# A change to a kernel

A Trainium2 kernel in raw Bass. Each change is traced through the code before it is run; then its result is given, and at the end why.

## The inputs

From the reference program:

~~~python
D_MODEL = 1024
BATCH = 1
SEQ = 256
DEPTH = 1
ATTN_HEAD_DIM = 64
ATTN_Q_HEADS = 16
ATTN_KV_HEADS = 2
ATTN_GROUP = ATTN_Q_HEADS // ATTN_KV_HEADS
ATTN_WIDTH = ATTN_Q_HEADS * ATTN_HEAD_DIM
ATTN_KV_WIDTH = ATTN_KV_HEADS * ATTN_HEAD_DIM
WINDOW = 128
ATTN_BLOCK = 128
HGRN_EXPAND = 128
HGRN_HEADS = D_MODEL // HGRN_EXPAND
HGRN_K = HGRN_EXPAND
HGRN_V = D_MODEL // HGRN_HEADS
HGRN_KEY_WIDTH = HGRN_HEADS * HGRN_K
HGRN_WIDTH = HGRN_HEADS * HGRN_V
CHUNK = 64
FFN_HIDDEN = -(-(8 * D_MODEL) // (3 * 256)) * 256
EPS = 1e-6
NEG_INF = -1e30
IN_SPLITS = (ATTN_WIDTH, ATTN_KV_WIDTH, ATTN_KV_WIDTH,
             HGRN_KEY_WIDTH, HGRN_KEY_WIDTH, HGRN_WIDTH, HGRN_WIDTH,
             D_MODEL, D_MODEL)
IN_WIDTH = sum(IN_SPLITS)
D_MIX = D_MODEL
SSD_WIDTH = D_MIX // 2
ATTN_WIDTH_2 = D_MIX - SSD_WIDTH
SSD_HEAD_DIM = 64
SSD_HEADS = SSD_WIDTH // SSD_HEAD_DIM
SSD_GROUPS = 2
SSD_HPG = SSD_HEADS // SSD_GROUPS
SSD_STATE = 128
SSD_CONV = 4
SSD_CHUNK = CHUNK
def setup_inputs(seed=0):
    out = dict(first_inputs(seed))
    for name, value in second_inputs(seed + 1).items():
        if name != "x":
            out[name + "_2"] = value
    return out
def setup_inputs(seed=0):
    import zlib
    import numpy as np
    out = dict(_drawn_inputs(seed))
    spreads = {}
    factors = {'b_in': 5.032,
     'attn_sinks': 8.0,
     'hgrn_lb_logits': 8.0,
     'hgrn_norm_g': 3.268,
     'norm_mix_w_2': 2.731,
     'ssd_conv_b_2': 8.0,
     'ssd_norm_w_2': 3.632,
     'norm_ffn_w_2': 3.052,
     'd_skip_2': 21.665}
    for name, (base, spread) in spreads.items():
        noise = np.random.default_rng([zlib.crc32(name.encode()), seed]).standard_normal(out[name].shape)
        drawn = base * np.exp(spread * noise) if base else spread * noise
        out[name] = __import__('jax').numpy.asarray(drawn.astype(out[name].dtype))
    for name, factor in factors.items():
        out[name] = (out[name] * factor).astype(out[name].dtype)
    return out
~~~

## The kernel

This version passes the check below. Parts that the changes do not touch are left out, as marked.

~~~python
from contextlib import ExitStack
import concourse.bass as bass
from concourse import mybir
F32 = mybir.dt.float32
F32R = mybir.dt.float32r
BF16 = mybir.dt.bfloat16
U32 = mybir.dt.uint32
ACT = mybir.ActivationFunctionType
ALU = mybir.AluOpType
AX_X = mybir.AxisListType.X
P = 128
D = 1024
KD = D // P
T = 256
TB = T // P
DH = 64
C = 64
FF = 2816
KF = FF // P
EPS = 1e-6
NEG = -1e30
NRAW, NHL = 4, 3
AHEAD = NHL - 1
KP = 4
W = 512
PAR = {}
NPAR = 0
# ... lines 28 to 33 left out
def cm_tiles(n=4):
    return [("cm", m, m * P) for m in range(n)]
def tm_tiles(off, width):
    return [("tm", 2 + j, off, width, j) for j in range(TB)]
def group(weights, segments, tiles, evac, operand, kblocks=KD, kbase=0):
    parts = [(k, min(KP, kblocks - k)) for k in range(0, kblocks, KP)]
    return dict(w=weights, seg=segments, tiles=tiles, evac=evac, act=operand, parts=parts, kbase=kbase)
GROUPS = {}
# ... lines 42 to 52 left out
NF = FF // 256
# ... lines 54 to 57 left out
    GROUPS[_name] = group("w_in_2", [(_c, W)], cm_tiles(), "AAAA", "P1")
GROUPS["v2"] = group("w_in_2", [(2568, W)], tm_tiles(0, W), "DD", "P1")
UNITS = [(1, 0, 0, 8, 1), (1, 0, 8, 8, 1), (1, 1, 0, 4, 2), (1, 1, 4, 4, 2), (1, 1, 8, 4, 2), (1, 1, 12, 4, 2),
         (2, 0, 0, 8, 1), (2, 1, 0, 4, 2), (2, 1, 4, 4, 2)]
NU1 = 6
WITH_ADA = [(_n, _i) for _n in ("q0", "q1") for _i in range(2)]
# ... lines 64 to 67 left out
def timeline():
# ... lines 69 to 71 left out
    def gemm(name, *after):
        parts = len(GROUPS[name]["parts"])
        for i in range(parts):
            tl.append(("panel", name, i))
            tl.extend(later)
            later.clear()
            if (name, i) in WITH_ADA:
                j = next(ada)
                tl.append(("ada", j))
                if j % 2:
                    later.append(("ada_sum", j // 2))
            if i == parts - 1:
                tl.append(("evac", name))
                if name.rstrip("0123456789") in ("f", "u", "xs", "bc"):
                    later.append(("tail", name))
            if i < len(after):
                tl.extend(after[i])
    def X(u):
        return [("pv", u - 1)] * (u > 0) + [("scores", u)] * (u < NU1)
    def Y(u):
        return [("pt", u)] * (u < NU1) + [("yT", u - 1)] * (u > 0)
# ... lines 93 to 110 left out
    gemm("bh1", [], [("merge",)])
# ... lines 112 to 118 left out
    gemm("xs")
# ... lines 120 to 131 left out
def build(nc, IN, out):
    TL = timeline()
    panels = [(e[1], e[2]) for e in TL if e[0] == "panel"]
    PIDX = {p: i for i, p in enumerate(panels)}
# ... lines 136 to 141 left out
    SIDX = {s: i for i, s in enumerate(stream)}
    slot_loads, landed = [0] * NRAW, []
    for i, (kind, q) in enumerate(stream):
        slot_loads[i % NRAW] += 16 * (len(GROUPS[panels[q][0]]["seg"]) if kind == "w" else 1)
        landed.append(slot_loads[i % NRAW])
    with ExitStack() as ctx:
        on = Signals()
        on.a_exp = ctx.enter_context(nc.semaphore("a_exp"))
        on.abc_psum = ctx.enter_context(nc.semaphore("abc_psum"))
        on.ada_done = ctx.enter_context(nc.semaphore("ada_done"))
        on.ada_psum = ctx.enter_context(nc.semaphore("ada_psum"))
        on.adt = ctx.enter_context(nc.semaphore("adt"))
        on.bcast = ctx.enter_context(nc.semaphore("bcast"))
        on.bm_psum = ctx.enter_context(nc.semaphore("bm_psum"))
        on.cb = ctx.enter_context(nc.semaphore("cb"))
        on.cb_psum = ctx.enter_context(nc.semaphore("cb_psum"))
        on.consts = ctx.enter_context(nc.semaphore("consts"))
        on.conv0 = ctx.enter_context(nc.semaphore("conv0"))
        on.conv_done = ctx.enter_context(nc.semaphore("conv_done"))
        on.dsink = ctx.enter_context(nc.semaphore("dsink"))
        on.dt_abs = ctx.enter_context(nc.semaphore("dt_abs"))
        on.dt_e = ctx.enter_context(nc.semaphore("dt_e"))
        on.dt_ln = ctx.enter_context(nc.semaphore("dt_ln"))
        on.dt_psum = ctx.enter_context(nc.semaphore("dt_psum"))
        on.dtw_hi = ctx.enter_context(nc.semaphore("dtw_hi"))
        on.dtw_lo = ctx.enter_context(nc.semaphore("dtw_lo"))
        on.dve_step = ctx.enter_context(nc.semaphore("dve_step"))
        on.esink = ctx.enter_context(nc.semaphore("esink"))
        on.evac_act = ctx.enter_context(nc.semaphore("evac_act"))
        on.evac_dve = ctx.enter_context(nc.semaphore("evac_dve"))
        on.ext_done = ctx.enter_context(nc.semaphore("ext_done"))
        on.ext_out = ctx.enter_context(nc.semaphore("ext_out"))
        on.g_done = ctx.enter_context(nc.semaphore("g_done"))
        on.hE1 = ctx.enter_context(nc.semaphore("hE1"))
        on.hE2 = ctx.enter_context(nc.semaphore("hE2"))
        on.hE3 = ctx.enter_context(nc.semaphore("hE3"))
        on.hE4 = ctx.enter_context(nc.semaphore("hE4"))
        on.hE5 = ctx.enter_context(nc.semaphore("hE5"))
        on.hKk = ctx.enter_context(nc.semaphore("hKk"))
        on.hKp = ctx.enter_context(nc.semaphore("hKp"))
        on.hQp = ctx.enter_context(nc.semaphore("hQp"))
        on.hQq = ctx.enter_context(nc.semaphore("hQq"))
        on.hS = ctx.enter_context(nc.semaphore("hS"))
        on.h_final = ctx.enter_context(nc.semaphore("h_final"))
        on.hat = ctx.enter_context(nc.semaphore("hat"))
        on.hat_psum = ctx.enter_context(nc.semaphore("hat_psum"))
        on.hb_done = ctx.enter_context(nc.semaphore("hb_done"))
        on.hdl = ctx.enter_context(nc.semaphore("hdl"))
        on.hdm = ctx.enter_context(nc.semaphore("hdm"))
        on.hf_log = ctx.enter_context(nc.semaphore("hf_log"))
        on.hfin = ctx.enter_context(nc.semaphore("hfin"))
        on.hk_done = ctx.enter_context(nc.semaphore("hk_done"))
        on.hkt = ctx.enter_context(nc.semaphore("hkt"))
        on.hkt_psum = ctx.enter_context(nc.semaphore("hkt_psum"))
        on.hkv_psum = ctx.enter_context(nc.semaphore("hkv_psum"))
        on.hq_done = ctx.enter_context(nc.semaphore("hq_done"))
        on.hs_done = ctx.enter_context(nc.semaphore("hs_done"))
        on.hsh = ctx.enter_context(nc.semaphore("hsh"))
        on.in_R2 = ctx.enter_context(nc.semaphore("in_R2"))
        on.in_brow = ctx.enter_context(nc.semaphore("in_brow"))
        on.in_dtw = ctx.enter_context(nc.semaphore("in_dtw"))
        on.in_par = ctx.enter_context(nc.semaphore("in_par"))
        on.in_rel = ctx.enter_context(nc.semaphore("in_rel"))
        on.in_x = [ctx.enter_context(nc.semaphore(f"in_x{b}")) for b in range(4)]
        on.k2_half = ctx.enter_context(nc.semaphore("k2_half"))
        on.kz = ctx.enter_context(nc.semaphore("kz"))
        on.kz_zero = ctx.enter_context(nc.semaphore("kz_zero"))
        on.lb_diff = ctx.enter_context(nc.semaphore("lb_diff"))
        on.lb_sig = ctx.enter_context(nc.semaphore("lb_sig"))
        on.c_silu = ctx.enter_context(nc.semaphore("c_silu"))
        on.merged = ctx.enter_context(nc.semaphore("merged"))
        on.mh = ctx.enter_context(nc.semaphore("mh"))
        on.mixed = ctx.enter_context(nc.semaphore("mixed"))
        on.negb = ctx.enter_context(nc.semaphore("negb"))
        on.negmax = ctx.enter_context(nc.semaphore("negmax"))
        on.o_bcast = ctx.enter_context(nc.semaphore("o_bcast"))
        on.o_copy = ctx.enter_context(nc.semaphore("o_copy"))
        on.o_psum = ctx.enter_context(nc.semaphore("o_psum"))
        on.o_rt = ctx.enter_context(nc.semaphore("o_rt"))
        on.o_rd = ctx.enter_context(nc.semaphore("o_rd"))
        on.o_sq = ctx.enter_context(nc.semaphore("o_sq"))
        on.oss_psum = ctx.enter_context(nc.semaphore("oss_psum"))
        on.ot_done = ctx.enter_context(nc.semaphore("ot_done"))
        on.ot_psum = ctx.enter_context(nc.semaphore("ot_psum"))
        on.out_done = ctx.enter_context(nc.semaphore("out_done"))
        on.out_part = ctx.enter_context(nc.semaphore("out_part"))
        on.panel_done = ctx.enter_context(nc.semaphore("panel_done"))
        on.pool_step = ctx.enter_context(nc.semaphore("pool_step"))
        on.probs = ctx.enter_context(nc.semaphore("probs"))
        on.probs_part = ctx.enter_context(nc.semaphore("probs_part"))
        on.pt_done = ctx.enter_context(nc.semaphore("pt_done"))
        on.pt_part = ctx.enter_context(nc.semaphore("pt_part"))
        on.pt_psum = ctx.enter_context(nc.semaphore("pt_psum"))
        on.pv_done = ctx.enter_context(nc.semaphore("pv_done"))
        on.pv_psum = ctx.enter_context(nc.semaphore("pv_psum"))
        on.act_fetch = ctx.enter_context(nc.semaphore("act_fetch"))
        on.hg_done = ctx.enter_context(nc.semaphore("hg_done"))
        on.sq2_done = ctx.enter_context(nc.semaphore("sq2_done"))
        on.ms2_done = ctx.enter_context(nc.semaphore("ms2_done"))
        on.rt2_done = ctx.enter_context(nc.semaphore("rt2_done"))
        on.rd2_done = ctx.enter_context(nc.semaphore("rd2_done"))
        on.rt_done = ctx.enter_context(nc.semaphore("rt_done"))
        on.rd_done = ctx.enter_context(nc.semaphore("rd_done"))
        on.scores_done = ctx.enter_context(nc.semaphore("scores_done"))
        on.seg = ctx.enter_context(nc.semaphore("seg"))
        on.seg_exp = ctx.enter_context(nc.semaphore("seg_exp"))
        on.sig_part = ctx.enter_context(nc.semaphore("sig_part"))
        on.snh = ctx.enter_context(nc.semaphore("snh"))
        on.snorm_done = ctx.enter_context(nc.semaphore("snorm_done"))
        on.sq_done = ctx.enter_context(nc.semaphore("sq_done"))
        on.ss_done = ctx.enter_context(nc.semaphore("ss_done"))
        on.stored = ctx.enter_context(nc.semaphore("stored"))
        on.sy = ctx.enter_context(nc.semaphore("sy"))
        on.sy_psum = ctx.enter_context(nc.semaphore("sy_psum"))
        on.tile_done = ctx.enter_context(nc.semaphore("tile_done"))
        on.tmp_done = ctx.enter_context(nc.semaphore("tmp_done"))
        on.u_ready = ctx.enter_context(nc.semaphore("u_ready"))
        on.u_silu = ctx.enter_context(nc.semaphore("u_silu"))
        on.uconv0 = ctx.enter_context(nc.semaphore("uconv0"))
        on.uconv_done = ctx.enter_context(nc.semaphore("uconv_done"))
        on.uh_done = ctx.enter_context(nc.semaphore("uh_done"))
        on.ur_zero = ctx.enter_context(nc.semaphore("ur_zero"))
        on.w_hi = ctx.enter_context(nc.semaphore("w_hi"))
        on.w_lo = ctx.enter_context(nc.semaphore("w_lo"))
        on.x_done = ctx.enter_context(nc.semaphore("x_done"))
        on.x_psum = ctx.enter_context(nc.semaphore("x_psum"))
        on.xc_done = ctx.enter_context(nc.semaphore("xc_done"))
        on.xd = ctx.enter_context(nc.semaphore("xd"))
        on.xd_psum = ctx.enter_context(nc.semaphore("xd_psum"))
        on.xr_zero = ctx.enter_context(nc.semaphore("xr_zero"))
        on.yT_done = ctx.enter_context(nc.semaphore("yT_done"))
        on.yT_psum = ctx.enter_context(nc.semaphore("yT_psum"))
        on.yTh = ctx.enter_context(nc.semaphore("yTh"))
        on.yrt = ctx.enter_context(nc.semaphore("yrt"))
        on.yrd = ctx.enter_context(nc.semaphore("yrd"))
        on.ybcast = ctx.enter_context(nc.semaphore("ybcast"))
        on.ysq = ctx.enter_context(nc.semaphore("ysq"))
        on.yss = ctx.enter_context(nc.semaphore("yss"))
        on.ytmp = ctx.enter_context(nc.semaphore("ytmp"))
        on.yz = ctx.enter_context(nc.semaphore("yz"))
        on.z_silu = ctx.enter_context(nc.semaphore("z_silu"))
        on.z_ready = ctx.enter_context(nc.semaphore("z_ready"))
        on.zh_done = ctx.enter_context(nc.semaphore("zh_done"))
        on.zt_done = ctx.enter_context(nc.semaphore("zt_done"))
        on.raw = [ctx.enter_context(nc.semaphore(f"raw{i}")) for i in range(NRAW)]
        TILE, USED, EV = {}, {}, {}
        tiles = plain = 0
        ev = {"A": 0, "D": 0}
        for name, part in panels:
            g = GROUPS[name]
            if part == len(g["parts"]) - 1:
                for m in range(len(g["tiles"])):
# ... lines 294 to 302 left out
        for name, part in panels:
            if part == 0:
                for m, t in enumerate(GROUPS[name]["tiles"]):
                    if t[1] in last:
                        BANKFREE[name, m] = last[t[1]]
                for m, t in enumerate(GROUPS[name]["tiles"]):
                    last[t[1]] = EV[name, m]
        def sb(name, shape, dt=F32):
            return ctx.enter_context(nc.sbuf_tensor(name, shape, dt))
# ... lines 312 to 314 left out
        p1H = sb("p1H", [P, KD, T], F32R)
        p1L = sb("p1L", [P, KD, T], F32R)
        hT = sb("hT", [P, KD, T])
        SCRK = 70
        arena = sb("arena", [P, (16 + SCRK) * 256])
        base = nc.sbuf_base - (16 + SCRK) * 1024
        def at(name, kb, shape, dt):
            return nc.alloc_sbuf_tensor_at(name, shape, dt, offset=base + kb * 1024)
        pyH = at("pyH", 0, [P, KD, T], F32R)
        pyL = at("pyL", 8, [P, KD, T], F32R)
        zH = at("zH", 0, [P, KF, T], F32R)
        zL = at("zL", 22, [P, KF, T], F32R)
        def scr(kb, *dims):
            n = 1
            for d in dims:
                n *= d
            v = arena[:, int((16 + kb) * 256):int((16 + kb) * 256) + n]
            if len(dims) == 1:
                return v
            names = "abc"[:len(dims)]
            return v.rearrange(f"p ({' '.join(names)}) -> p {' '.join(names)}", **dict(zip(names[1:], dims[1:])))
        xtok = scr(12, TB, D)
        vrow, dtw, ext = scr(10, P), scr(10.5, KD, 8), scr(40, 384)[0:8]
        SQ, TMP, SQ2, HG = scr(44, KD, T), scr(52, KD, T), scr(28, KD, T), scr(36, KD, T)
        aQ, aK, aKZ, aV = scr(0, KD, T), scr(8, T), scr(66, 4, T), scr(9, TB, P)
        PR, PT, YT = scr(12, 8, P), scr(16, 8, P), scr(20, 512)
        hQp, hKp, hAT, hKT, hS = scr(0, 4, T), scr(4, 4, T), scr(8, 8, P), scr(12, TB, 512), scr(16, 3, 512)
        GA, GB = scr(22, KD, T), scr(30, KD, T)
# ... lines 343 to 345 left out
        XC, XR = scr(0, 8, T), scr(8, 4, T + 3)
        SG, CB, XD = scr(22, 4, 384), scr(28, 384), scr(30, TB, 512)
        sY, sZ, sT = scr(34, 4, T), scr(38, 4, T), scr(42, 4, T)
        q2, k2z, v2, R2 = scr(46, 4, T), scr(50, 8, T), scr(58, TB, 512), scr(62, 8, T)
        TG, ZT = scr(60, 2, T), scr(62, 2, T)
        UR, UC = scr(30, 4, T + 2), scr(36, 4, T)
        OT, OUT = scr(0, KD, T), scr(8, TB, D)
# ... lines 353 to 358 left out
        UT = sb("UT", [P, P], BF16)
        reset = sb("reset", [P, T], BF16)
        R0, R1, R2a, oR0, oR1 = (sb(n, [P, w]) for n, w in (("R0", TB), ("R1", TB), ("R2a", TB), ("oR0", 8), ("oR1", 8)))
        fetch, fetch2 = sb("fetch", [P, 1]), sb("fetch2", [P, 1])
        acc = sb("acc", [P, W])
        brow = sb("brow", [P, D])
        eps, negb = sb("eps", [P, 1]), sb("negb", [P, 58])
# ... lines 366 to 368 left out
        RM, NM, DS, ES, SU, RD = (sb(n, [P, 2, 8]) for n in ("RM", "NM", "DS", "ES", "SU", "RD"))
        E5 = sb("E5", [P, 4, 4])
        dtH, dtL = sb("dtH", [P, KD, 8], F32R), sb("dtL", [P, KD, 8], F32R)
        DT, DR, DA, DE, ADT = (sb(n, [P, TB, 8]) for n in ("DT", "DR", "DA", "DE", "ADT"))
        nega, Bs = sb("nega", [P, 8]), sb("Bs", [P, 6, 8])
        ext_dram = nc.dram_tensor("ext_dram", (8, 384), F32).ap()
        ps = ctx.enter_context(nc.psum_tensor("ps", [P, 8, 512], F32))
        ss, ss2 = ps[:, 4:6, 0], ps[:, 6:8, 0]
        rb = ps[:, 6, 256:512]
        rb2 = ps[:, 7, 256:512]
        yss, yrb = ps[:, 2:4, 256], ps[:, 3, 256:512]
        adaps = ps[:, 7, 0:4]
        sc45 = ps[:, 4:6, :].rearrange("p b n -> p (b n)")
        pt67 = ps[:, 6:8, :].rearrange("p b n -> p (b n)")
        def pc(name, i=0, n=1):
            return par[:, PAR[name][0] + i:PAR[name][0] + i + n]
        FIRST_USE = ("q0", "ba0", "bh0", "out0", "f0", "down0", "xs", "oo0", "u0", "dd0")
        OPND = {"P1": (p1H, p1L), "PY": (pyH, pyL), "Z": (zH, zL)}
        def operand_ready(name, k):
            if name[:3] == "out":
                return on.merged, 1
            if name[:2] == "ba":
                return on.yT_done, NU1
            if name[:2] == "bh":
                return on.hs_done, k // 4 + 1
            if name[:2] == "oo":
                return (on.snorm_done, 1) if k < 4 else (on.yT_done, 9)
            if name[:4] == "down":
                return on.z_ready, k // 2 + 1
            if name[:2] == "dd":
                return on.z_ready, NF + k // 2 + 1
            return on.u_ready, 8 * ("q0", "f0", "xs", "u0").index(name) + k + 1
        def h_ready(n, k):
            if n == 0:
                return on.x_done, k + 1
            return EV[f"{('out', 'down', 'oo', 'dd')[n - 1]}{k // 4}", k % 4]
        block = ctx.enter_context(nc.Block())
        @block.sync
        def _(sp):
# ... lines 408 to 412 left out
            for i, (kind, q) in enumerate(stream):
# ... lines 414 to 438 left out
                if kind == "w" and panels[q] == ("xs", 1):
# ... lines 440 to 447 left out
        def _(pool):
            steps = [0]
            def step(ins):
                steps[0] += 1
                ins.then_inc(on.pool_step, 1)
                pool.wait_ge(on.pool_step, steps[0])
            def select(t, cond, fill, op=ALU.is_ge):
                base_, mult, stp = cond
                step(pool.affine_select(out=t, in_=t, compare_op=op, fill=fill, base=base_,
                                        pattern=[[stp, t.shape[-1]]], channel_multiplier=mult))
# ... lines 458 to 490 left out
        def _(act):
            def split_hi(q):
                i = SIDX["w", q]
                nk = GROUPS[panels[q][0]]["parts"][panels[q][1]][1]
                wd = sum(w for _, w in GROUPS[panels[q][0]]["seg"])
                act.wait_ge(on.raw[i % NRAW], landed[i])
                if q >= NHL:
                    act.wait_ge(*USED[q - NHL])
                nc.scalar.activation(wH[:, q % NHL, 0:nk, 0:wd], raw[:, i % NRAW, 0:nk, 0:wd], ACT.Copy).then_inc(on.w_hi, 1)
# ... lines 500 to 529 left out
                def each(dst, f, **kw):
                    for m, t in enumerate(GROUPS[name]["tiles"]):
                        if GROUPS[name]["evac"][m] == "A":
                            act.wait_ge(on.tile_done, TILE[name, m])
                            bias = {a: b(m) if callable(b) else b for a, b in kw.items()}
                            nc.scalar.activation(dst(m), ps[:, t[1], 0:T], f, **bias).then_inc(on.evac_act, 1)
# ... lines 536 to 622 left out
            for e in TL:
# ... lines 624 to 679 left out
                elif k == "hA":
                    s = e[1]
                    act.wait_ge(on.hkt_psum, s + 1)
                    for j in range(TB):
                        nc.scalar.activation(hKT[:, j], ps[:, 5 + j, :], ACT.Copy).then_inc(on.hkt, 1)
                elif k == "hC":
                    s = e[1]
                    for j in range(TB):
                        act.wait_ge(on.o_psum, 2 * s + j + 1)
                        v = ps[:, 4 + 3 * j, :].rearrange("p (h n) -> p h n", h=4)
                        nc.scalar.activation(T1[:, :, j * P:(j + 1) * P], v, ACT.Copy).then_inc(on.o_copy, 1)
                        nc.scalar.activation(T2[:, :, j * P:(j + 1) * P], v, ACT.Square).then_inc(on.o_sq, 1)
                elif k == "hD":
                    s = e[1]
                    act.wait_ge(on.oss_psum, s + 1)
                    nc.scalar.activation(oR0[:], ps[:, 5, 0:8], ACT.Sqrt, scale=1.0 / P,
                                         bias=eps[:, 0:1]).then_inc(on.o_rt, 1)
                elif k == "hsplit":
                    s = e[1]
                    act.wait_ge(on.hfin, s + 1)
                    act.wait_ge(*USED[PIDX["ba1", 1]])
                    nc.scalar.activation(pyH[:, 4 * s:4 * s + 4], YF0 if s == 0 else T1, ACT.Copy).then_inc(on.hsh, 1)
                elif k == "merge":
                    act.wait_ge(on.mixed, 8)
                    nc.scalar.activation(p1H[:], GA, ACT.Copy).then_inc(on.mh, 1)
# ... lines 705 to 712 left out
                elif k == "snorm":
                    act.wait_ge(on.yz, 1)
                    nc.scalar.activation(sT, sY, ACT.Square).then_inc(on.ysq, 1)
                    act.wait_ge(on.yss, 1)
                    nc.scalar.activation(R0[:], yss, ACT.Sqrt, scale=1.0 / 512, bias=eps[:, 0:1]).then_inc(on.yrt, 1)
                    act.wait_ge(on.ytmp, 1)
                    nc.scalar.activation(pyH[:, 0:4], sY, ACT.Copy).then_inc(on.snh, 1)
                elif k == "store":
                    for j in range(TB):
                        for b in range(2):
                            act.wait_ge(on.ot_psum, 2 * j + b + 1)
                            nc.scalar.activation(OUT[:, j, b * 512:(b + 1) * 512], ps[:, 4 + 2 * j + b, :], ACT.Copy).then_inc(on.out_done if b else on.out_part, 1)
        @block.vector
        def _(dve):
            v = nc.vector
            steps = [0]
            def step(ins):
                steps[0] += 1
                ins.then_inc(on.dve_step, 1)
                dve.wait_ge(on.dve_step, steps[0])
            def tt(o, a, b, op):
                return v.tensor_tensor(o, a, b, op)
            def stt(o, a, s, b, op0, op1):
                return v.scalar_tensor_tensor(out=o, in0=a, scalar=s, in1=b, op0=op0, op1=op1)
            def split_lo(q):
                i = SIDX["w", q]
                nk = GROUPS[panels[q][0]]["parts"][panels[q][1]][1]
                wd = sum(w for _, w in GROUPS[panels[q][0]]["seg"])
                dve.wait_ge(on.w_hi, q + 1)
                tt(wL[:, q % NHL, 0:nk, 0:wd], raw[:, i % NRAW, 0:nk, 0:wd],
                       wH[:, q % NHL, 0:nk, 0:wd].bitcast(F32), ALU.subtract).then_inc(on.w_lo, 1)
            def norm(n):
                if n == 2:
                    for k in range(KD):
                        dve.wait_ge(*h_ready(n, k))
                        v.tensor_scalar(HG[:, k], hT[:, k], pc("norm_final_g", k), None, ALU.mult).then_inc(on.hg_done, 1)
                if n == 0:
                    split_lo(0)
# ... lines 751 to 763 left out
                if n == 4:
                    for k in range(KD):
                        stt(OT[:, k], hT[:, k], gain(k), rb, ALU.mult, ALU.mult).then_inc(on.ot_done, 1)
                    return
                def low(k):
                    dve.wait_ge(on.uh_done, 8 * n + k + 1)
                    if n < 2:
                        tt(p1L[:, k], TMP[:, k], p1H[:, k].bitcast(F32), ALU.subtract).then_inc(on.u_ready, 1)
                    else:
                        o = (0 if n == 2 else 24) + k
                        stt(p1L[:, k], TMP[:, k], mod[:, o:o + 1], p1H[:, k].bitcast(F32), ALU.add,
                            ALU.subtract).then_inc(on.u_ready, 1)
                for k in range(KD):
                    stt(TMP[:, k], src[:, k], gain(k), rb, ALU.mult, ALU.mult).then_inc(on.tmp_done, 1)
                    if k >= 2:
                        low(k - 2)
# ... lines 780 to 783 left out
                if n == 2:
                    for k in range(KD):
                        tt(hT[:, k], HG[:, k], rb2, ALU.mult).then_inc(on.h_final, 1)
            def evac(name):
# ... lines 788 to 791 left out
                if name == "kv":
                    dve.wait_ge(on.evac_act, EV[name, 0][1])
                    for gr in range(2):
                        for b in range(2):
# ... lines 796 to 801 left out
                elif g == "hq":
                    dve.wait_ge(on.evac_act, EV[name, 3][1])
                    tt(hQ, hQ, T1, ALU.mult).then_inc(on.hq_done, 1)
                elif g == "hf":
                    dve.wait_ge(on.lb_sig, 2)
                    for h in range(4):
                        dve.wait_ge(on.evac_act, EV[name, h][1])
                        v.tensor_scalar(hK[:, h], T2[:, h], oml[:, 4 * i + h:4 * i + h + 1], None,
                                        ALU.mult).then_inc(on.hk_done, 1)
# ... lines 811 to 819 left out
                elif g == "ba":
                    for m in range(4):
                        dve.wait_ge(on.tile_done, TILE[name, m])
                        tt(GA[:, 4 * i + m], ps[:, m, 0:T], GA[:, 4 * i + m], ALU.mult).then_inc(on.evac_dve, 1)
                elif g == "bh":
                    for m in range(4):
# ... lines 826 to 885 left out
            for e in TL:
# ... lines 887 to 1006 left out
                elif k == "hB":
# ... lines 1008 to 1013 left out
                    for c in (1, 2):
                        dve.wait_ge(on.hkv_psum, 3 * s + c + 1)
                        for h in range(4):
                            cs = slice(h * P, h * P + P)
                            ins = stt(hS[:, c, cs], hS[:, c - 1, cs], E5[:, h, c:c + 1], ps[:, bank[c], cs], ALU.mult,
                                      ALU.add)
                            ins.then_inc(on.hS, 1)
                        dve.wait_ge(on.hS, 9 * s + 4 * c + 1)
                elif k == "hD":
# ... lines 1023 to 1028 left out
                    for h in range(4):
                        ins = stt((YF0 if s == 0 else T1)[:, h], T1[:, h], pc("hgrn_norm_g", 4 * s + h), hG[:, h],
                                  ALU.mult, ALU.mult)
                        if h < 3:
                            step(ins)
                    ins.then_inc(on.hfin, 1)
                    dve.wait_ge(on.hfin, s + 1)
                elif k == "hsplit":
                    s = e[1]
                    dve.wait_ge(on.hsh, s + 1)
                    tt(pyL[:, 4 * s:4 * s + 4], YF0 if s == 0 else T1, pyH[:, 4 * s:4 * s + 4].bitcast(F32),
                           ALU.subtract).then_inc(on.hs_done, 1)
                elif k == "merge":
                    dve.wait_ge(on.mh, 1)
                    tt(p1L[:], GA, p1H[:].bitcast(F32), ALU.subtract).then_inc(on.merged, 1)
# ... lines 1044 to 1063 left out
                elif k == "sA":
# ... lines 1065 to 1071 left out
                    for x in range(6):
                        c = x if x < 4 else x - 2
                        step(tt(SG[:, :, x * C:(x + 1) * C],
                                sc45.rearrange("p (h n) -> p h n", h=4)[:, :, c * C:(c + 1) * C],
                                Bs[:, x, 4 * g:4 * g + 4].unsqueeze(2).broadcast_to([P, 4, C]), ALU.add))
                    v.tensor_scalar(SG, SG, 0.0, None, ALU.min).then_inc(on.seg, 1)
                    dve.wait_ge(on.seg, g + 1)
                    dve.wait_ge(on.cb_psum, g + 1)
# ... lines 1080 to 1093 left out
                elif k == "snorm":
                    tt(sY, sY, sZ, ALU.mult).then_inc(on.yz, 1)
                    dve.wait_ge(on.yz, 1)
                    dve.wait_ge(on.yrt, 1)
                    v.reciprocal(R1[:], R0[:]).then_inc(on.yrd, 1)
                    dve.wait_ge(on.ybcast, 1)
                    for t in range(4):
                        ins = stt(sY[:, t], sY[:, t], pc("ssd_norm_w", t), yrb, ALU.mult, ALU.mult)
                        if t < 3:
                            step(ins)
                    ins.then_inc(on.ytmp, 1)
                    dve.wait_ge(on.ytmp, 1)
                    dve.wait_ge(on.snh, 1)
                    tt(pyL[:, 0:4], sY, pyH[:, 0:4].bitcast(F32), ALU.subtract).then_inc(on.snorm_done, 1)
# ... lines 1108 to 1112 left out
        def _(pe):
            mm = nc.tensor.matmul
            def tr(o, i):
                return nc.tensor.transpose(o, i, ident[:])
            def spread(o, column):
                return mm(o, column.broadcast_to([P, P]), ident[:], start=True, stop=True)
            latest, ada_sums = [None], [0]
            def banks_read():
                if latest[0]:
                    n = len(GROUPS[latest[0]]["tiles"])
                    pe.wait_ge(*EV[latest[0], n - 2])
                    pe.wait_ge(*EV[latest[0], n - 1])
            def panel(name, part):
                q = PIDX[name, part]
                g = GROUPS[name]
                k0, nk = g["parts"][part]
                aH, aL = OPND[g["act"]]
                slot = q % NHL
                final = part == len(g["parts"]) - 1
                pe.wait_ge(on.w_lo, SIDX["w", q] + 1)
                if part == 0:
                    latest[0] = name
                def product(t, k):
                    for x, (wt, at_) in enumerate(((wH, aH), (wH, aL), (wL, aH))):
                        st = part == 0 and k == 0 and x == 0
                        en = final and k == nk - 1 and x == 2
                        if t[0] == "cm":
                            last = mm(ps[:, t[1], 0:T], wt[:, slot, k, t[2]:t[2] + P], at_[:, k0 + k, :],
                                      start=st, stop=en)
                        else:
                            last = mm(ps[:, t[1], 0:t[3]], at_[:, k0 + k, t[4] * P:(t[4] + 1) * P],
                                      wt[:, slot, k, t[2]:t[2] + t[3]], start=st, stop=en)
                    return last
                if part == 0 and name in FIRST_USE:
                    for m, t in enumerate(g["tiles"]):
                        if (name, m) in BANKFREE:
                            pe.wait_ge(*BANKFREE[name, m])
                    for k in range(nk):
                        pe.wait_ge(*operand_ready(name, k))
                        for t in g["tiles"]:
                            last = product(t, k)
                else:
                    for m, t in enumerate(g["tiles"]):
                        if part == 0 and (name, m) in BANKFREE:
                            pe.wait_ge(*BANKFREE[name, m])
                        for k in range(nk):
                            if m == 0 and name in FIRST_USE:
                                pe.wait_ge(*operand_ready(name, k0 + k))
                            last = product(t, k)
                        if final:
                            last.then_inc(on.tile_done, 1)
                if not final:
                    last.then_inc(on.panel_done, 1)
            pe.wait_ge(on.pool_step, 5)
            for e in TL:
# ... lines 1168 to 1219 left out
                elif k == "scores":
# ... lines 1221 to 1224 left out
                    if u > 1:
                        pe.wait_ge(on.yT_done, u - 1)
                    if kind == 1:
                        pe.wait_ge(on.consts, 1)
                        pe.wait_ge(*EV["q1", 3])
                        pe.wait_ge(on.kz, 4)
                        pe.wait_ge(on.ada_done, 2)
                    else:
                        pe.wait_ge(*EV["q2", 3])
                        pe.wait_ge(*EV["k2", 3])
                        pe.wait_ge(on.in_R2, 16)
                        pe.wait_ge(on.seg, 2)
# ... lines 1237 to 1249 left out
                elif k == "pt":
                    u = e[1]
                    pe.wait_ge(on.probs, u + 1)
                    if u:
                        pe.wait_ge(on.pv_done, u)
                        pe.wait_ge(on.pt_done, u)
                    if u == NU1:
                        pe.wait_ge(on.sy, 4)
                        pe.wait_ge(on.cb, 2)
                    for b in range(8):
                        last = tr(pt67[:, b * P:(b + 1) * P], PR[:, b, :])
                    last.then_inc(on.pt_psum, 1)
                elif k == "pv":
                    u = e[1]
                    kind, n, h0, nh, nk = UNITS[u]
                    pe.wait_ge(on.pt_done, u + 1)
                    if kind == 1:
                        pe.wait_ge(*EV["kv", 2])
                    else:
                        pe.wait_ge(*EV["v2", 1])
                    for hh in range(nh):
                        h = h0 + hh
# ... lines 1272 to 1276 left out
                elif k == "yT":
                    u = e[1]
                    kind, n, h0, nh, nk = UNITS[u]
                    pe.wait_ge(on.pv_done, u + 1)
                    nxt = u + 1 < len(UNITS) and UNITS[u + 1][0] == kind
                    pe.wait_ge(on.probs, u + 1 + nxt)
# ... lines 1283 to 1285 left out
                elif k == "hA":
# ... lines 1287 to 1289 left out
                    if s == 0:
                        pe.wait_ge(on.yT_done, NU1)
                        pe.wait_ge(on.pv_done, NU1)
                        pe.wait_ge(on.probs, NU1)
                    else:
# ... lines 1295 to 1307 left out
                elif k == "hB":
                    s = e[1]
                    pe.wait_ge(*EV[f"hi{s}", 1])
                    pe.wait_ge(on.hkt, 2 * s + 2)
                    for c in range(3):
# ... lines 1313 to 1345 left out
                elif k == "dt":
                    pe.wait_ge(on.dtw_lo, 1)
                    for j in range(TB):
                        for kk in range(KD):
                            pe.wait_ge(on.u_ready, 16 + kk + 1)
                            js = slice(j * P, (j + 1) * P)
                            for x, (wt, at_) in enumerate(((dtH, p1H), (dtH, p1L), (dtL, p1H))):
# ... lines 1353 to 1397 left out
                elif k == "snorm":
                    pe.wait_ge(on.ysq, 1)
                    banks_read()
                    for t in range(4):
                        for j in range(TB):
                            last = mm(yss[:, j:j + 1], sT[:, t, j * P:(j + 1) * P], ones[:, 0:1], start=t == 0,
                                      stop=t == 3)
                    last.then_inc(on.yss, 1)
                    pe.wait_ge(on.yrd, 1)
                    for j in range(TB):
# ... lines 1408 to 1417 left out
INPUTS = ["x", "w_in", "b_in", "w_branch_attn", "w_branch_hgrn", "w_out", "w_ffn_gate", "w_ffn_up", "w_ffn_down",
          "w_ada_2", "w_in_2", "w_out_2", "w_up_2", "w_down_2"]
def kernel(**inputs):
# ... lines 1421 to 1423 left out
    def cols(a):
        return np.asarray(a).reshape(-1, P).T
    def rows(a):
        return np.broadcast_to(np.asarray(a).reshape(1, -1), (P, np.asarray(a).size))
# ... lines 1428 to 1440 left out
    for name, a in given.items():
        arrays["in_" + name] = a
        IN[name] = nc.dram_tensor("in_" + name, a.shape, mybir.dt.from_np(a.dtype), kind="ExternalInput").ap()
    out = nc.dram_tensor("out", (1, T, D), F32, kind="ExternalOutput").ap()
# ... lines 1445 to 1447 left out
~~~

## The check

Each version is built for the chip and then run in the instruction-level simulator with its race detector on. The run must end, and the outputs must be finite and agree with the reference within bounds. A version can fail by a data race, a semaphore race, a deadlock, NaN or inf, wrong values, a read of memory that it has not written, or a refusal by the build. The simulator fills memory that was never written with NaN and refuses most reads of bytes that still belong to an earlier tile.

## Change 1, to the kernel above

~~~diff
--- before.py
+++ after.py
@@ -108,7 +108,7 @@
     gemm("ba0", [("hA", 1)], [("hB", 1)])
     gemm("ba1", [("hC", 1)], [("hsplit", 0), ("hD", 1), ("hsplit", 1)])
     gemm("bh0")
-    gemm("bh1", [], [("merge",)])
+    gemm("bh1", [("merge", 0)], [("merge", 1)])
     gemm("out0")
     gemm("out1", [], [("norm", 1)])
     for i in range(NF):
@@ -116,7 +116,7 @@
     gemm("down0")
     gemm("down1", [], [], [], [("mod",)], [], [("norm", 2)])
     assert next(ada, None) is None, "every panel of w_ada has its place"
-    gemm("xs")
+    gemm("xs", [("h_final",)])
     gemm("bc", [("dt",)])
     gemm("q2", [], [("xdt",), ("sA", 0)])
     gemm("k2", [("sY", 0), ("sA", 1)], [("sY", 1), ("scores", 6)])
@@ -386,13 +386,13 @@
         OPND = {"P1": (p1H, p1L), "PY": (pyH, pyL), "Z": (zH, zL)}
         def operand_ready(name, k):
             if name[:3] == "out":
-                return on.merged, 1
+                return on.merged, k + 1
             if name[:2] == "ba":
                 return on.yT_done, NU1
             if name[:2] == "bh":
                 return on.hs_done, k // 4 + 1
             if name[:2] == "oo":
-                return (on.snorm_done, 1) if k < 4 else (on.yT_done, 9)
+                return (on.snorm_done, k + 1) if k < 4 else (on.yT_done, 9)
             if name[:4] == "down":
                 return on.z_ready, k // 2 + 1
             if name[:2] == "dd":
@@ -436,7 +436,7 @@
                 if i == 10:
                     sp.wait_ge(on.ext_done, 1)
                     sp.dma_start(ext_dram[:, :], ext).then_inc(on.ext_out, 16)
-                if kind == "w" and panels[q] == ("xs", 1):
+                if kind == "w" and panels[q] == ("bc", 1):
                     sp.wait_ge(on.ext_out, 16)
                     sp.wait_ge(on.u_ready, 24)
                     sp.dma_start(R2, bass.AP(ext_dram.tensor, 0, [[1, P], [384, 8], [1, T]])).then_inc(on.in_R2, 16)
@@ -700,8 +700,9 @@
                     act.wait_ge(*USED[PIDX["ba1", 1]])
                     nc.scalar.activation(pyH[:, 4 * s:4 * s + 4], YF0 if s == 0 else T1, ACT.Copy).then_inc(on.hsh, 1)
                 elif k == "merge":
-                    act.wait_ge(on.mixed, 8)
-                    nc.scalar.activation(p1H[:], GA, ACT.Copy).then_inc(on.mh, 1)
+                    for kk in range(4 * e[1], 4 * e[1] + 4):
+                        act.wait_ge(on.mixed, kk + 1)
+                        nc.scalar.activation(p1H[:, kk], GA[:, kk], ACT.Copy).then_inc(on.mh, 1)
                 elif k == "dt":
                     act.wait_ge(on.dt_abs, 1)
                     nc.scalar.activation(DE[:], DA[:], ACT.Exp).then_inc(on.dt_e, 1)
@@ -711,12 +712,15 @@
                     act.wait_ge(on.seg, e[1] + 1)
                     nc.scalar.activation(SG, SG, ACT.Exp).then_inc(on.seg_exp, 1)
                 elif k == "snorm":
-                    act.wait_ge(on.yz, 1)
-                    nc.scalar.activation(sT, sY, ACT.Square).then_inc(on.ysq, 1)
+                    nc.scalar.activation(fetch[:], eps[:], ACT.Sqrt).then_inc(on.act_fetch, 1)
+                    for t in range(4):
+                        act.wait_ge(on.yz, t + 1)
+                        nc.scalar.activation(sT[:, t], sY[:, t], ACT.Square).then_inc(on.ysq, 1)
                     act.wait_ge(on.yss, 1)
                     nc.scalar.activation(R0[:], yss, ACT.Sqrt, scale=1.0 / 512, bias=eps[:, 0:1]).then_inc(on.yrt, 1)
-                    act.wait_ge(on.ytmp, 1)
-                    nc.scalar.activation(pyH[:, 0:4], sY, ACT.Copy).then_inc(on.snh, 1)
+                    for t in range(4):
+                        act.wait_ge(on.ytmp, t + 1)
+                        nc.scalar.activation(pyH[:, t], sY[:, t], ACT.Copy).then_inc(on.snh, 1)
                 elif k == "store":
                     for j in range(TB):
                         for b in range(2):
@@ -781,9 +785,6 @@
                 low(KD - 1)
                 if n == 0:
                     split_lo(1)
-                if n == 2:
-                    for k in range(KD):
-                        tt(hT[:, k], HG[:, k], rb2, ALU.mult).then_inc(on.h_final, 1)
             def evac(name):
                 g = name.rstrip("0123456789")
                 i = int(name[len(g):] or 0)
@@ -1039,8 +1040,12 @@
                     tt(pyL[:, 4 * s:4 * s + 4], YF0 if s == 0 else T1, pyH[:, 4 * s:4 * s + 4].bitcast(F32),
                            ALU.subtract).then_inc(on.hs_done, 1)
                 elif k == "merge":
-                    dve.wait_ge(on.mh, 1)
-                    tt(p1L[:], GA, p1H[:].bitcast(F32), ALU.subtract).then_inc(on.merged, 1)
+                    for kk in range(4 * e[1], 4 * e[1] + 4):
+                        dve.wait_ge(on.mh, kk + 1)
+                        tt(p1L[:, kk], GA[:, kk], p1H[:, kk].bitcast(F32), ALU.subtract).then_inc(on.merged, 1)
+                elif k == "h_final":
+                    for kk in range(KD):
+                        tt(hT[:, kk], HG[:, kk], rb2, ALU.mult).then_inc(on.h_final, 1)
                 elif k == "dt":
                     dve.wait_ge(on.dt_psum, 1)
                     f = lambda n: pc(n, 0, 8).unsqueeze(1).broadcast_to([P, TB, 8])
@@ -1092,19 +1097,22 @@
                                  ps[:, 7, t * T:(t + 1) * T], ALU.mult, ALU.add).then_inc(on.sy, 1)
                         dve.wait_ge(on.sy, 2 * g + t + 1)
                 elif k == "snorm":
-                    tt(sY, sY, sZ, ALU.mult).then_inc(on.yz, 1)
-                    dve.wait_ge(on.yz, 1)
+                    for t in range(4):
+                        dve.wait_ge(*EV["z", t])
+                        tt(sY[:, t], sY[:, t], sZ[:, t], ALU.mult).then_inc(on.yz, 1)
                     dve.wait_ge(on.yrt, 1)
                     v.reciprocal(R1[:], R0[:]).then_inc(on.yrd, 1)
+                    dve.wait_ge(on.yz, 4)
                     dve.wait_ge(on.ybcast, 1)
+                    def low(t):
+                        dve.wait_ge(on.snh, t + 1)
+                        tt(pyL[:, t], sY[:, t], pyH[:, t].bitcast(F32), ALU.subtract).then_inc(on.snorm_done, 1)
                     for t in range(4):
-                        ins = stt(sY[:, t], sY[:, t], pc("ssd_norm_w", t), yrb, ALU.mult, ALU.mult)
-                        if t < 3:
-                            step(ins)
-                    ins.then_inc(on.ytmp, 1)
-                    dve.wait_ge(on.ytmp, 1)
-                    dve.wait_ge(on.snh, 1)
-                    tt(pyL[:, 0:4], sY, pyH[:, 0:4].bitcast(F32), ALU.subtract).then_inc(on.snorm_done, 1)
+                        stt(sY[:, t], sY[:, t], pc("ssd_norm_w", t), yrb, ALU.mult, ALU.mult).then_inc(on.ytmp, 1)
+                        if t >= 2:
+                            low(t - 2)
+                    low(2)
+                    low(3)
                 if k == "norm" and e[1] == 2:
                     v.memset(XR[:, :, 0:3], 0.0).then_inc(on.xr_zero, 1)
                 if k == "norm" and e[1] == 3:
@@ -1345,6 +1353,7 @@
                     last.then_inc(on.o_bcast, 1)
                 elif k == "dt":
                     pe.wait_ge(on.dtw_lo, 1)
+                    pe.wait_ge(on.h_final, KD)
                     for j in range(TB):
                         for kk in range(KD):
                             pe.wait_ge(on.u_ready, 16 + kk + 1)
@@ -1396,9 +1405,9 @@
                         last = mm(o[:, P:T], XD[:, 1, h * DH:(h + 1) * DH], SG[:, hh, T:T + P], start=False, stop=True)
                     last.then_inc(on.sy_psum, 1)
                 elif k == "snorm":
-                    pe.wait_ge(on.ysq, 1)
                     banks_read()
                     for t in range(4):
+                        pe.wait_ge(on.ysq, t + 1)
                         for j in range(TB):
                             last = mm(yss[:, j:j + 1], sT[:, t, j * P:(j + 1) * P], ones[:, 0:1], start=t == 0,
                                       stop=t == 3)
~~~

### Trace

1. The hunks, in order.
   - The timeline splits `("merge",)` into `("merge", 0)` after panel 0 of bh1 and `("merge", 1)` after panel 1. It also adds `("h_final",)` after panel 0 of xs.
   - `operand_ready` now returns `on.merged, k + 1` and `on.snorm_done, k + 1`.
   - The R2 DMA trigger moves from ("xs", 1) to ("bc", 1).
   - ACT merge works per block on GA and p1H, with `mixed` and `mh`.
   - ACT snorm gains a Sqrt into `fetch` and works per tile on sT and pyH (`yz`, `ysq`, `ytmp`, `snh`).
   - The DVE h_final loop leaves `norm(2)` for its own event (hT, HG, rb2 in bank 7). DVE merge becomes per block (p1L, `merged`).
   - DVE snorm becomes per tile, with waits on `EV["z", t]` and a pipelined `low(t)`.
   - PE dt gains `wait_ge(on.h_final, KD)`, and PE snorm waits `ysq` per tile.

2. Merge counts. Event 0 gives kk = 0..3, with waits `mixed` 1..4, `mh` reaching 4 and `merged` reaching 4. Event 1 gives kk = 4..7, ending at `mixed` 8, `mh` 8, `merged` 8. The old code waited for `mixed` 8 once, so eight increments exist. The increment lines are left out with part of evac; bh0 has four tiles and bh1 four, so 1..4 fit bh0. DVE does the bh0 evac before event 0 in the timeline, so the ACT wait needs nothing that comes after it. There is no cycle.

3. Can the ACT write of p1H[:, 0] overtake a PE read of p1H? The old wait followed bh1; the new one follows a bh0 tile. bh reads pyH/pyL, as `operand_ready` names `hs_done` for it. Matmuls complete in program order (the Trainium skill's "TensorE: Matmul & The Clock Gate"), so the bh0 `tile_done` behind `mixed` 1 puts all P1 products issued before bh0 behind it. bh1, still running, does not read p1H. The p1L write waits for `mh` kk + 1, which inherits the same order.

4. Does each out0 product see its data? out0 is in FIRST_USE. Part 0 waits `operand_ready(name, k)` for k = 0..3, giving `merged` 1..4. Part 1 waits with k0 + k = 4..7 at m == 0, giving 5..8. `merged` follows the p1L write, which waited for the p1H write, so both operands are covered. out1 comes later on the in-order PE. GA[:, 4..7] may be written while GA[:, 0..3] is read; the blocks are disjoint.

5. h_final. DVE now runs `tt(hT[:, kk], HG[:, kk], rb2, ...)` after xs panel 0. Can rb2, bank 7 columns 256..511, be overwritten or collide with another engine meanwhile? xs tiles are cm tiles in banks 0..3, and PE then meets xs panel 1 and bc panel 0. The next item is dt, which now holds `pe.wait_ge(on.h_final, KD)`. Eight increments meet KD = 8. DVE needs nothing from dt to get there, so this wait ends.

6. HG lies at scratch 36..44 KiB. The overlapping buffers include ext (40..41.5), UC (36..40), sY (34..38), sZ (38..42) and sT (42..46). XR at 8..12 and XC at 0..8 are clear of it. The evacuation of xs is left out in part; its DVE work comes later than h_final on the same queue. The waits for bcast and HG stood earlier in norm(2), in lines partly left out, and still precede the move.

7. R2 DMA. ("bc", 1) exists because KD = 8 and KP = 4 give two parts, so the trigger fires once. R2 occupies 62..70 KiB. `u_ready` 24 means 8·2 + 8, so norm 2 has ended and ZT (62..64) and aKZ (66..70) belong to finished work. The reader waits `on.in_R2, 16` in scores of kind 2, first issued inside k2, after bc. The raw load for bc does not depend on scores 6. One DMA and a full 16 agree with the semaphore rule.

8. ACT snorm prefetch. `fetch[:]` is [P, 1] in SBUF and eps is an initialised [P, 1] tile already used as bias; the ACT operands are legal. No printed wait reads `act_fetch`. Earlier writers of `fetch` are in left-out lines, so no verdict can rest there. Nothing in the printed code reads its value.

9. DVE snorm, first half. For t = 0 the wait `EV["z", 0]` precedes `tt(sY[:, 0], sY[:, 0], sZ[:, 0])`, then `yz` is 1; for t = 3 `yz` is 4. sY arrives from stt instructions each followed by `dve.wait_ge(on.sy, ...)`. Can the EV wait hang? PE issues the z tiles without needing `yz`, and their evacuation is queued before snorm if z precedes it; that timeline line is left out. The old code multiplied by sZ at this event, which required the same earlier position.

10. Square and the sum. ACT waits `yz` t + 1, squares the tile and increments `ysq` t + 1; PE waits `ysq` t + 1. `yss[:, j]` puts j = 0 in bank 2 and j = 1 in bank 3, so the two open groups do not share a bank. Each group starts at t == 0, and because the banks differ its `first_mm` cannot clear the other's bits, as the Trainium skill's "PSUM — Partial Sum Buffer" describes. `banks_read()` still precedes the first product and waits for the last two tiles of the latest group.

11. Does the in-place scaling of sY overtake ACT's squares? DVE waits `yrt`, which follows `yss`, which follows `ysq` 4. So all squares have read sY. The wait `yz` 4 orders the DVE products before the scaling, as the `yrt` wait already does; the order is needed because the Trainium skill's "VectorE: DVE Perf Modes" says the DRAIN does not secure a same-engine read after write. The `ybcast` wait covers yrb.

12. Pipelining. t = 0 and 1 scale only; t = 2 scales and runs low(0); t = 3 scales and runs low(1); then low(2) and low(3). low(0) waits `snh` 1, ACT waited `ytmp` 1, so DVE's own write of sY[:, 0] is complete through that chain. low(3) needs `snh` 4, which needs `ytmp` 4, issued before it. There is no cycle. The removed `step` calls separated writes to disjoint sY tiles, so no dependence went with them.

13. Reader of pyL and pyH. oo0 waits `snorm_done` k + 1 for k = 0..3, and the four low calls give exactly 4. k ≥ 4 keeps `yT_done` 9. pyH[:, t] is written after `yss`, so PE's block 1 reads of pyH and of zH at the same address are behind it. The new inner `low` lives in the vector function; norm defines its own, so it is not captured.

14. Weighing. No printed line shows a lost order, and all new counts meet their increments. The riskiest new access is the delayed read of rb2 and HG by DVE, closed by `pe.wait_ge(on.h_final, KD)` at dt. What remains is hidden lines: old waits on single counts of the split semaphores, `fetch` reuse, and the evacuation of z. The forecast is a pass.

Verdict before the run: it passes the check (chance of passing: 80 in 100).

### Result

The version failed with a data race.

~~~text
PsumBankConflict: PSUM bank conflict (core 0): PE WRITE(ps) and the earlier DVE READ(ps) both use PSUM bank 3, partitions 0-31, and nothing orders them: the earlier instruction is DVE instruction #578 and engine PE is only synchronized with DVE instructions through #577.
Prior Instruction I-3039 : DVE TensorScalarPtr out=[dt.float32@arena_set+13568:[[22016, 128], [1, 256]]] in=[dt.float32@arena_set+13568:[[22016, 128], [1, 256]], dt.float32@par_set+217:[[398, 128], [1, 1]], dt.float32@ps_set+1792:[[4096, 128], [1, 256]]] op0=AluOpType.mult reverse0=False op1=AluOpType.mult reverse1=False apply_transpose=False is_tensor_scalar_addr=False is_scalar_tensor_tensor=True is_tensor_tensor_scan=False negate_second_output=False  update:S[ytmp]++1
Current Instruction I-8711 :  PE Matmult out=[dt.float32@ps_set+1536:[[4096, 128], [1, 256]]] in=[dt.float32r@pyH_49_set:[[2048, 128], [1, 256]], dt.float32r@wH_set+2432:[[6144, 128], [1, 128]]] start_tensor_calc=True stop_tensor_calc=False tile_size=(128, 128) tile_position=(0, 0) 
~~~

## Trying a fix

The message sets a PE matmul write at ps element 1536, bank 3, against DVE #578, which reads ps element 1792, also bank 3, and increments `ytmp`. That read is `yrb`. Arena offset 13568 is 12800 + 3·256, so #578 is the snorm scaling of t = 3. The queue runs stt 0, 1, 2, low(0), stt 3. low(0) is #577, the last DVE instruction PE is synchronized with. The new `return (on.snorm_done, k + 1) if k < 4` lets oo0 start at `snorm_done` 1, where the old single increment followed all scalings. BANKFREE orders only group evacuations. PE must see `ytmp` 4 before oo0 writes; a wait there keeps the per-tile operand waits. The other delayed PSUM read, `rb2` in h_final, already has its wait at dt.

~~~diff
--- before.py
+++ after.py
@@ -1152,4 +1152,6 @@
                                       wt[:, slot, k, t[2]:t[2] + t[3]], start=st, stop=en)
                     return last
+                if name == "oo0" and part == 0:
+                    pe.wait_ge(on.ytmp, 4)
                 if part == 0 and name in FIRST_USE:
                     for m, t in enumerate(g["tiles"]):
~~~

`ytmp` receives exactly four increments, the fourth at the completion of the last `yrb` read, so every oo0 write follows all four reads. Reaching it needs only `snh` 1 from ACT, and no later PE work, so no cycle forms. `snorm_done` still gates each operand tile. The remaining risk is a second fault in work after oo0 or in left-out lines that the first one hid; the printed counts and buffer overlaps show none. Chance of passing: 88 in 100.

The patched version passed the check.

The run confirms that the wait for `ytmp` 4 ends the conflict; the patched version was not run on a chip. It cures the fault and keeps the per-tile signals. It orders slightly more than it must: the k = 0 products of `oo0` for banks 0 to 2 wait too, though only bank 3 holds `yrb`. A wait before the first bank 3 product would free only these, since part 0 of `oo0` runs k in the outer loop and PE issues in order. "Reaching it needs only `snh` 1 from ACT" is false: `yrt` and PE's `ybcast` precede it.

## Why change 1 failed

The rule that decides the case is that a TensorE write to a PSUM bank needs every earlier VectorE or ScalarE access to the same bank and 32-partition quadrant, in whatever columns, ordered before it. Before the change, the one `snorm_done` increment gave that order, since it came after all four scalings.

The columns are disjoint, but the Trainium skill's "PSUM — Partial Sum Buffer" says a TensorE write and a VectorE read in one bank and quadrant at the same time raise PSUM_COLLISION and can return wrong data. On a chip the run could end with that error and wrong values in tile 3 of `sY` (not run).

The trace in hindsight. Step 13 went wrong. It counted `snorm_done` k + 1 against the four `low` calls as operand readiness only, and did not ask what else the old `(on.snorm_done, 1)` held back. Step 11 closed `yrb` with "The `ybcast` wait covers yrb", which covers the write before the read, not the next PE write after it. Step 12 wrote out the order t = 2, `low(0)`, t = 3, then looked for a lost dependence only among the `sY` tiles, not at the `yrb` read that now follows `low(0)`.

The printed `yrb` definition, the bank list of `cm_tiles`, and `BANKFREE`, which holds evacuations of earlier GEMM tiles and never the `yrb` read, would have shown it. The tile list of `oo0` itself is in left-out lines; the message shows its write to bank 3. Step 5 asked exactly this question about `rb2` and found its wait; step 11 did not repeat it for `yrb`. Step 14's "No printed line shows a lost order" is therefore false; the patched version supplies the lost order with one wait.

Step 6 also omits `GB` (30 to 38 KiB) from the buffers overlapping `HG`; no run points to a fault there.

To carry over. When one completion signal is split into per-tile increments, check what the old late signal also protected: list every access by VectorE or ScalarE, after the first increment, to a PSUM bank that the newly released matmuls write, by bank and quadrant and not by column.
